# A change to a kernel

A Trainium2 kernel in Tile. Each change is traced through the code before it is run; then its result is given, and at the end why.

## The inputs

From the reference program:

~~~python
D_MODEL = 1024
BATCH = 1
SEQ = 1024
DEPTH = 1
MLA_HEADS = 8
QK_NOPE_DIM = 64
QK_ROPE_DIM = 32
QK_HEAD_DIM = QK_NOPE_DIM + QK_ROPE_DIM
V_HEAD_DIM = 64
Q_LORA_RANK = 384
KV_LORA_RANK = 256
ROPE_THETA = 10000.0
Q_BLOCK = 128
RWKV_HEADS = 8
RWKV_HEAD_DIM = 64
RWKV_DIM = RWKV_HEADS * RWKV_HEAD_DIM
DECAY_LORA = 64
AAA_LORA = 64
GATE_LORA = 128
GN_EPS = RWKV_HEAD_DIM * 1e-5
MLA_COLS = Q_LORA_RANK + KV_LORA_RANK + QK_ROPE_DIM
RWKV_COLS = 3 * RWKV_DIM + DECAY_LORA + AAA_LORA + GATE_LORA
GATE_COLS = 2 * D_MODEL
IN_COLS = MLA_COLS + RWKV_COLS + GATE_COLS
D_FF = 4 * D_MODEL
PLE_DIM = 256
RMS_EPS = 1e-6
kernel_name = "hybrid_mla_rwkv7_gated_block"
_first_inputs = setup_inputs
_narrow_inputs = setup_inputs
~~~

The reference program's inputs, by name, type and shape:

~~~text
x: float32 [1, 1024, 1024]
p: float32 [1, 1, 1024, 256]
positions: int32 [1, 1024]
g_mix: float32 [1, 1024]
w_in: float32 [1, 1024, 4512]
g_q_a: float32 [1, 384]
w_uq: float32 [1, 384, 768]
g_kv_a: float32 [1, 256]
w_ukv: float32 [1, 256, 1024]
w_o_mla: float32 [1, 512, 1024]
mu_rwkv: float32 [1, 1792]
w0: float32 [1, 512]
w2: float32 [1, 64, 512]
a0: float32 [1, 512]
a2: float32 [1, 64, 512]
g2: float32 [1, 128, 512]
k_k: float32 [1, 512]
k_a: float32 [1, 512]
r_k: float32 [1, 8, 64]
ln_x_w: float32 [1, 512]
ln_x_b: float32 [1, 512]
w_o_rwkv: float32 [1, 512, 1024]
w_out: float32 [1, 1024, 1024]
g_ffn: float32 [1, 1024]
w_ffn_up: float32 [1, 1024, 4096]
w_ffn_down: float32 [1, 4096, 1024]
g_ple: float32 [1, 1024]
w_ple_gate: float32 [1, 1024, 1024]
w_ple_proj: float32 [1, 256, 1024]
g_final: float32 [1024]
~~~

## The kernel

This version passes the check below. Parts that the changes do not touch are left out, as marked.

~~~python
import math
from contextlib import ExitStack
import numpy as np
import concourse.bass as bass
import concourse.tile as tile
from concourse import mybir
from concourse.masks import make_identity
from concourse._compat import with_exitstack
F32 = mybir.dt.float32
F32R = mybir.dt.float32r
BF16 = mybir.dt.bfloat16
I32 = mybir.dt.int32
AF = mybir.ActivationFunctionType
ALU = mybir.AluOpType
AX = mybir.AxisListType
PSUM = bass.MemoryType.PSUM
DRAM = bass.MemoryType.DRAM
P = 128
D = 1024
S = 1024
NB = D // P
H = 8
NOPE = 64
ROPE = 32
QKD = NOPE + ROPE
VD = 64
QR = 384
KVR = 256
RD = 512
MLA_COLS = QR + KVR + ROPE
RWKV_COLS = 3 * RD + 256
G0 = MLA_COLS + RWKV_COLS
DFF = 4096
PLE = 256
RMS_EPS = 1e-6
GN_EPS = 64 * 1e-5
EXPH = math.exp(-0.5)
CH = 64
NCH = S // CH
GT = 128
# ... lines 41 to 47 stand in the diff
T_PROJ = 4
EV = 2
ORDER = (0, 1, 2, 3)
V0 = 1
T_LEFT = 60
T_REST = 40
RV0 = 2
def rope_columns():
    f = (np.float32(10000.0) ** (-np.arange(16, dtype=np.float32) / np.float32(16))).astype(np.float32)
    p = np.arange(P)
    cos = p < 96
    sign = np.where(cos | (p % 32 >= 16), 1.0, -1.0)
    return np.stack([f[p % 16], sign, np.where(cos, math.pi / 2, 0.0)], 1).astype(np.float32)
@with_exitstack
def tile_block(
    ctx, tc, x, p, positions, g_mix, w_in, g_q_a, w_uq, g_kv_a, w_ukv, w_o_mla,
    mu_rwkv, w0, w2, a0, a2, g2, k_k, k_a, r_k, ln_x_w, ln_x_b, w_o_rwkv,
    w_out, g_ffn, w_ffn_up, w_ffn_down, g_ple, w_ple_gate, w_ple_proj, g_final, freq, out,
):
    nc = tc.nc
    V, A, T, G = nc.vector, nc.scalar, nc.tensor, nc.gpsimd
    names = iter(range(10**7))
    x, out = x[0], out[0]
    p = p[0, 0]
    w_in, w_uq, w_ukv, w_o_mla = w_in[0], w_uq[0], w_ukv[0], w_o_mla[0]
    w2, a2, g2, w_o_rwkv, w_out = w2[0], a2[0], g2[0], w_o_rwkv[0], w_out[0]
    w_up, w_down, w_pg, w_pp = w_ffn_up[0], w_ffn_down[0], w_ple_gate[0], w_ple_proj[0]
    cp = ctx.enter_context(tc.tile_pool(name="const", bufs=1))
    wp = ctx.enter_context(tc.tile_pool(name="wts", bufs=2))
    psq = {}
    LOH = (slice(0, 64), slice(64, 128))
    dp = ctx.enter_context(tc.tile_pool(name="scratch", bufs=1, space=DRAM))
    def nm(s):
        return f"{s}_{next(names)}"
    def pool(stack, name, space=None):
        kw = {} if space is None else {"space": space}
        return stack.enter_context(tc.tile_pool(name=name, bufs=1, reuse_waits="tile", **kw))
    def psd(shape=(P, 2, 512), s="psd"):
        return psq["p"].tile(list(shape), F32, tag="psd", bufs=psq["nd"], name=nm(s))
    def psa(shape=(P, 512), s="psa"):
        return psq["p"].tile(list(shape), F32, tag="psa", bufs=2, name=nm(s))
    def pss(shape=(P, 2, 512), s="pss"):
        return psq["p"].tile(list(shape), F32, tag="pss", bufs=2, name=nm(s))
    def scratch(shape, s):
        return dp.tile(list(shape), F32, tag=s, name=s)
    p0 = ctx.enter_context(ExitStack())
    psq["p"], psq["nd"] = pool(p0, "ps0", PSUM), 3
    def load_w(W, r0, kb, c0, cw):
        raw = wp.tile([P, kb, cw], F32, tag="wr", bufs=WR, name=nm("wr"))
        nc.sync.dma_start(raw, W[r0:r0 + kb * P, c0:c0 + cw].rearrange("(k q) c -> q k c", q=P))
        return raw
    col = {}
    def load_params(rows, q, name):
# ... lines 101 to 103 left out
        at = 0
        for key, ap, k in rows:
            if key == "r_k":
# ... lines 107 to 109 left out
            q.dma_start(prow[at:at + k], ap)
            col[key] = (pc, at)
            at += k
        return prow, pc, n
    def param_columns(prow, pc, n):
        ps = psa(s="pps")
        T.transpose(out=ps[:, :n], in_=prow, identity=ident[:n, :n])
        V.tensor_copy(pc, ps[:, :n])
    def pcol(name, j=0, n=1):
        pc, at = col[name]
        return pc[:, at + j:at + j + n]
    xst = ctx.enter_context(ExitStack())
    xp = pool(xst, "xslots")
    def xslot(i, dt=F32R, s="xs"):
        return xp.tile([P, S], dt, tag=f"x{i}", name=nm(s))
    s0 = ctx.enter_context(ExitStack())
    tp = pool(s0, "st0")
    def ta(s="ta"):
        return tp.tile([P, S], F32, tag="ta", bufs=13, name=nm(s))
    xts, kraw = [], []
    for tb in range(NB):
        xts.append(ta("xt"))
        nc.sync.dma_start(xts[tb], x[tb * P:(tb + 1) * P, :])
        if tb in (1, 3):
            kraw.append(load_w(w_in, 0, NB, MLA_COLS + RD + len(kraw) * P, P))
    ident = cp.tile([P, P], F32, name="ident")
    make_identity(nc, ident)
# ... lines 137 to 143 left out
    G.memset(cmask, 0.0)
    G.affine_select(out=cmask, in_=cmask, pattern=[[-1, P]], compare_op=ALU.is_ge, fill=NEG, base=0, channel_multiplier=1)
    m_incl = cp.tile([P, CH], F32, name="m_incl")
    m_strict = cp.tile([P, CH], F32, name="m_strict")
    for m, off in ((m_incl, 0), (m_strict, -1)):
        G.memset(m, 1.0)
        for h in range(2):
            r = slice(h * 64, h * 64 + 64)
            G.affine_select(out=m[r], in_=m[r], pattern=[[1, CH]], compare_op=ALU.is_ge, fill=0.0, base=off, channel_multiplier=-1)
# ... lines 153 to 159 left out
    ones = cp.tile([P, P], F32, name="ones")
    V.memset(ones, 1.0)
# ... lines 162 to 164 left out
    def rms_rstd(pool, ss, n, eps, w):
        v = pool.tile([P, w], F32, name=nm("rv"), tag=f"rv{w}")
        s = pool.tile([P, w], F32, name=nm("rs"), tag=f"rs{w}")
        r = pool.tile([P, w], F32, name=nm("rr"), tag=f"rr{w}")
        V.tensor_scalar(v, ss, 1.0 / n, eps, ALU.mult, ALU.add)
        A.activation(s, v, AF.Sqrt)
        V.reciprocal(r, s)
        V.tensor_tensor(s, r, r, ALU.mult)
        V.tensor_tensor(s, s, v, ALU.mult)
        V.tensor_scalar(s, s, -0.5, 1.5, ALU.mult, ALU.add)
        V.tensor_tensor(r, r, s, ALU.mult)
        return r
    def split_w(views, kb, m):
        wh = wp.tile([P, kb, m], F32R, tag="wh", bufs=2, name=nm("wh"))
        wl = wp.tile([P, kb, m], F32R, tag="wl", bufs=2, name=nm("wl"))
        for dst, src in views:
            A.copy(dst(wh), src)
            V.tensor_tensor(dst(wl), src, dst(wh).bitcast(F32), ALU.subtract)
        return wh, wl
    def mm_steps(acc, wh, wl, kb, rh, rl):
        for wt, rr in ((wh, (rh, rl)), (wl, (rh,))):
            for k in range(kb):
                for ri, r in enumerate(rr):
                    for h in range(2):
                        T.matmul(acc[:, h, :], lhsT=wt[:, k, :], rhs=r[k][:, h * 512:h * 512 + 512],
                                 start=wt is wh and k == 0 and ri == 0, stop=wt is wl and k == kb - 1)
                yield 0.43 * len(rr)
    def mm_cols(acc, wh, wl, kb, rh, rl, sl):
        for wt, rr in ((wh, (rh, rl)), (wl, (rh,))):
            for k in range(kb):
                for ri, r in enumerate(rr):
                    T.matmul(acc, lhsT=wt[:, k, :], rhs=r[k][:, sl], start=wt is wh and k == 0 and ri == 0, stop=wt is wl and k == kb - 1)
    def flat(t):
        return t.rearrange("q h c -> q (h c)")
    def dense(W, r0, kb, c0, ncols, rh, rl, evac, chunk=128, m0=0, hold=0, mid=None):
        held = []
        for c in range(c0, c0 + ncols, chunk):
            cw = min(chunk, c0 + ncols - c)
            raw = load_w(W, r0, kb, c, cw)
            for m in range(0, cw, P):
                wh, wl = split_w([(lambda t: t, raw[:, :, m:m + P])], kb, P)
                acc = psd()
                yield from mm_steps(acc, wh, wl, kb, rh, rl)
                held.append((m0 + (c - c0 + m) // P, acc))
                if len(held) == hold:
                    mid()
                if len(held) >= hold:
                    hold = 0
                    for e in held:
                        evac(*e)
                    held = []
    def run(g):
        for _ in g:
            pass
# ... lines 219 to 237 left out
    def col_stats(pool, sq, dst_ps, c):
        for tb in range(NB):
            T.matmul(dst_ps[:, tb * c[1] + c[0]:tb * c[1] + c[0] + 1], lhsT=sq[:, tb * P:(tb + 1) * P], rhs=ones[:, 0:1], start=True, stop=True)
    def bcast_tokens(pool, r, dst, i):
        ps = psa(s="rT")
        T.transpose(out=ps[:NB, :P], in_=r, identity=ident)
# ... lines 244 to 247 left out
    def sumsq_rstd(pool, tot, n, dst, i):
        st = psa(s="st")
        col_stats(pool, tot, st, (0, 1))
        bcast_tokens(pool, rms_rstd(pool, st[:, :NB], n, RMS_EPS, NB), dst, i)
    def add_square(tt, acc, i, b):
        if i == 0:
            acc[0] = tt("ssq")
            A.activation(acc[0], b, AF.Square)
        else:
            t = tt("sq")
            A.activation(t, b, AF.Square)
            V.tensor_tensor(acc[0], acc[0], t, ALU.add)
    def split_act(src, hi, lo, scale=None):
        if scale is None:
            A.copy(hi, src)
            V.tensor_tensor(lo, src, hi.bitcast(F32), ALU.subtract)
        else:
            A.activation(hi, src, AF.Copy, scale=scale)
            V.scalar_tensor_tensor(lo, src, scale, hi.bitcast(F32), ALU.mult, ALU.subtract)
# ... lines 267 to 281 left out
    prj_d = scratch([D, S], "prj_d")
# ... lines 283 to 291 left out
    with s0:
# ... lines 293 to 296 left out
        for q in range(4):
            two = range(2 * q, 2 * q + 2)
# ... lines 299 to 307 left out
            sl = slice(q * 256, q * 256 + 256)
            for f in range(0, NB, 2):
                pt = psa(s="xT")
# ... lines 311 to 334 left out
        ps = psa((P, 4, P), s="selps")
# ... lines 336 to 343 left out
        def evac_k(j, acc):
# ... lines 345 to 351 left out
            for h in range(2):
                hs = slice(h * 512, h * 512 + 512)
# ... lines 354 to 382 left out
        for which in range(3):
            for j in range(4):
                cs = slice(j * P, (j + 1) * P)
# ... lines 386 to 389 left out
                for h in range(2):
                    hs = slice(h * 512, h * 512 + 512)
# ... lines 392 to 427 left out
    with ExitStack() as wk:
# ... lines 429 to 431 left out
        def t4(s="t4"):
            return mp.tile([P, S], F32, tag="t4", bufs=2, name=nm(s))
# ... lines 434 to 453 left out
        def norm_latent(ms, n, g, i):
            rb = te("rb")
# ... lines 456 to 460 left out
        def kpe_raw():
            raw = load_w(w_in, 0, NB, QR + KVR, ROPE)
# ... lines 463 to 516 left out
        with ExitStack() as rg:
            ep = src["early"] = pool(rg, "early")
            def early(g):
                sw, k, a, e1, e2, ah = (t2k(n) for n in ("sw", "k", "a", "e1", "e2", "ah"))
# ... lines 521 to 533 left out
                for c in range(2):
                    ps = psa((P, 4, CH), s="L")
                    for j in range(4):
                        for h in range(2):
                            R = LOH[h]
# ... lines 539 to 543 left out
            def inverse(b):
# ... lines 545 to 548 left out
                X = ep.tile([P, 32, 32], F32, tag="X", bufs=1, name=nm("X"))
# ... lines 550 to 552 left out
                pr = ep.tile([P, 1024], F32, tag="prd", bufs=1, name=nm("prd"))
# ... lines 554 to 597 left out
        with ExitStack() as rg:
            kp = pool(rg, "late")
            def pre(g):
# ... lines 601 to 607 left out
                for h in range(2):
                    R = LOH[h]
# ... lines 610 to 618 left out
                for h in range(2):
                    R = LOH[h]
# ... lines 621 to 629 left out
                st = kp.tile([P, 8, 2, CH], F32, tag="st", bufs=2, name=nm("st"))
# ... lines 631 to 636 left out
                for c in range(2):
                    ar = kp.tile([P, 8, CH], F32, tag="ar", bufs=4, name=nm("ar"))
                    for h in range(2):
                        R, O = LOH[h], LOH[1 - h]
                        ps = psa((P, 4, P), s="sc")
# ... lines 642 to 649 left out
                return kp.tile([P, 2, 4, CH], F32, tag="W", bufs=2, name=nm("W"))
            def chain(ci):
                g, c = divmod(ci, 2)
                G_ = grp[g]
                q3, st, dc, ar = G_["q3"], G_["st"], G_["dc"], G_[c]
# ... lines 655 to 661 left out
                v, W = state["v"], state["W"]
                pv = psa((P, 4, CH), s="vT")
                for j in range(4):
                    for h in range(2):
                        R, O = LOH[h], LOH[1 - h]
# ... lines 667 to 676 left out
                for h in range(2):
                    R = LOH[h]
                    V.tensor_tensor(dt[R], W[R, h], dc[R, c:8:2].unsqueeze(2).to_broadcast([64, 4, CH]), ALU.mult)
                pc_ = psx.tile([P, 2, 4, CH], F32, tag="pc", bufs=1, name=nm("pc"))
                py = psx.tile([P, 4, CH], F32, tag="py", bufs=1, name=nm("py"))
# ... lines 682 to 686 left out
                for j in range(4):
                    for h in range(2):
                        R = LOH[h]
                        T.matmul(py[R, j, :], lhsT=q3[R, 2, 2 * j + c, :], rhs=W[R, h, j, :], start=j == 0, stop=False)
                yield 2
                for j in range(4):
                    for h in range(2):
                        R = LOH[h]
# ... lines 695 to 702 left out
                for h in range(2):
                    R = LOH[h]
# ... lines 705 to 721 left out
            def finish(g, yc, ys):
# ... lines 723 to 726 left out
                pt = psa((P, 4, 2, CH), s="yT")
                for j in range(4):
                    for cc in range(2):
                        for h in range(2):
                            R = LOH[h]
# ... lines 732 to 744 left out
            def recurrence():
                W = new_w()
# ... lines 747 to 763 left out
    with ExitStack() as rg:
        sp = pool(rg, "att")
        scale = QKD**-0.5
        N, R, X = slice(0, 64), slice(64, 96), slice(96, 128)
        def slot(i, dt=F32, s="slot"):
            return sp.tile([P, S], dt, tag=f"s{i}", name=nm(s))
# ... lines 770 to 806 left out
        with ExitStack() as pst:
# ... lines 808 to 822 left out
            def value_weights():
                views = []
                for k in range(2):
                    raw = load_w(w_ukv, k * P, 1, 0, H * 128).rearrange("q o (h c) -> q (o h) c", c=128)
# ... lines 827 to 831 left out
            def values(b0, b1, ps):
                for tb in range(b0, b1):
                    acc = ps()
                    n = 0
                    for k in range(2):
                        for a, b in ((ch, wv[0]), (cl, wv[0]), (ch, wv[1])):
                            T.matmul(acc, lhsT=a[k][:, tb * P:(tb + 1) * P], rhs=b[:, k, :], start=n == 0, stop=n == 5)
                            n += 1
                    A.copy(vt[tb // 2][:, tb % 2, :], acc)
# ... lines 841 to 843 left out
            def keys(h, ps):
                rv = load_w(w_ukv, 0, 2, h * P, 256).rearrange("q k (h c) -> q k h c", c=128)
                wh, wl = split_w([(lambda t, i=i: t[:, :, i * 64:i * 64 + 64], rv[:, :, i, 0:64]) for i in range(2)], 2, P)
                for b in range(2):
                    bs = slice(b * 512, b * 512 + 512)
                    acc = ps("kn")
                    mm_cols(acc, wh, wl, 2, ch, cl, bs)
                    for i in range(2):
                        k = kt[(h + i) % 4]
                        split_act(acc[i * 64:i * 64 + 64], k[0][N, bs], k[1][N, bs])
                    yield 1.3
            def queries(h, ps):
                if h % 2 == 0:
                    raw = wp.tile([P, 3, 2 * QKD], F32, tag="wr", bufs=WR, name=nm("uq"))
                    nc.sync.dma_start(raw, w_uq[:, h * QKD:(h + 2) * QKD].rearrange("(k q) c -> q k c", q=P))
                    uq[0] = raw
# ... lines 860 to 863 left out
                for b in range(2):
                    bs = slice(b * 512, b * 512 + 512)
                    acc = ps("qp")
                    mm_cols(acc, wh, wl, 3, qh, ql, bs)
                    split_act(acc[N], q[0][N, bs], q[1][N, bs], scale)
                    t1 = sp.tile([P, 512], F32, tag="t1", bufs=1, name=nm("t1"))
                    t2 = sp.tile([P, 512], F32, tag="t2", bufs=1, name=nm("t2"))
                    V.scalar_tensor_tensor(t1[R], acc[R], scale, tab[R, bs], ALU.mult, ALU.mult)
                    V.scalar_tensor_tensor(t2[R], acc[X], scale, tab[X, bs], ALU.mult, ALU.mult)
                    G.tensor_tensor(t1[R], t1[R], t2[R], ALU.add)
                    A.copy(q[0][R, bs], t1[R])
                    G.tensor_tensor(q[1][R, bs], t1[R], q[0][R, bs].bitcast(F32), ALU.subtract)
# ... lines 876 to 878 left out
            run(weave([(main, T_REST), (prep, 20)]))
            kt = [(xslot(8 + 2 * i, F32R, "kh"), xslot(9 + 2 * i, F32R, "kl")) for i in range(4)]
            split_act(kpe[0][R], kt[0][0][R], kt[0][1][R])
            A.copy(kt[1][0][R], kt[0][0][R])
            V.tensor_copy(kt[1][1][R], kt[0][1][R])
            run(keys(0, psv))
            run(values(V0, NB, psa_v))
            for i in range(2, 4):
                for a in range(2):
                    G.dma_start(kt[i][a][R], kt[0][a][R])
        pa = pool(rg, "psC", PSUM)
# ... lines 890 to 897 left out
        def front(h, q2):
            (qh_, ql_), (kh_, kl_) = qt[h], kt[h % 4]
            prs = []
            for i in range(2):
# ... lines 902 to 906 left out
                qs = slice(qb * P, (qb + 1) * P)
                sc = pa.tile([P, 2, 512], F32, tag="pss", bufs=2, name=nm("s"))
                for pi in range(pieces):
                    ks = slice(pi * w, pi * w + wc)
                    lastp = pi == pieces - 1
                    T.matmul(sc[:, pi, :wc], lhsT=qh_[0:96, qs], rhs=kh_[0:96, ks], start=True, stop=False)
                    T.matmul(sc[:, pi, :wc], lhsT=qh_[0:96, qs], rhs=kl_[0:96, ks], start=False, stop=False)
                    T.matmul(sc[:, pi, :wc], lhsT=ql_[0:96, qs], rhs=kh_[0:96, ks], start=False, stop=not lastp)
                    if lastp:
                        T.matmul(sc[:, pi, w - P:w], lhsT=identb, rhs=cmask, start=False, stop=True)
                nmx = sp.tile([P, 1], F32, tag="nmx", bufs=4, name=nm("nmx"))
                V.tensor_reduce(nmx, sc[:, :pieces, :w], AX.XY, ALU.max, negate=True)
                pr_t = slot((10, 11, 14, 15)[state["pr"] % 4], F32, "prob")
                state["pr"] += 1
                rs = sp.tile([P, 1], F32, tag="rs", bufs=4, name=nm("rs"))
                A.activation(pr_t[:, :n].rearrange("q (a b) -> q a b", a=pieces), sc[:, :pieces, :w], AF.Exp, bias=nmx, accum_out=rs)
                ri = sp.tile([P, 1], F32, tag="ri", bufs=4, name=nm("ri"))
                V.reciprocal(ri, rs)
                V.tensor_scalar(pr_t[:, :n], pr_t[:, :n], ri, None, ALU.mult)
                prs.append(pr_t)
                yield 0.17 * (qb + 1) + 0.1
            state["back"] = (h, q2, prs)
        def back(h, q2, prs):
            pr, hr = h // 2, slice(h % 2 * 64, h % 2 * 64 + 64)
            if h % 2 == 0 and q2 == ORDER[0]:
                oh[pr], ol[pr] = xslot(pr, F32R, "oh"), xslot(4 + pr, F32R, "ol")
            pts = []
            for i in range(2):
                qb = 2 * q2 + i
                pT = slot(12 + i, F32, "probT")
                for g in range((qb + 4) // 4):
                    nb = min(4, qb + 1 - 4 * g)
                    tp_ = ps1("pT", 2, "pT")
                    for b in range(nb):
                        T.transpose(out=tp_[:, b * P:(b + 1) * P], in_=prs[i][:, (4 * g + b) * P:(4 * g + b + 1) * P], identity=ident)
                    state["ev"] += 1
                    if state["ev"] % EV:
                        A.copy(pT[:, g * 512:g * 512 + nb * P], tp_[:, :nb * P])
                    else:
                        V.tensor_copy(pT[:, g * 512:g * 512 + nb * P], tp_[:, :nb * P])
                pts.append(pT)
                yield 0.1 * (qb + 1)
            po = ps1("po", 1, "po")
            for kb in range(2 * q2 + 2):
                for i in range(2):
                    qb = 2 * q2 + i
                    if kb <= qb:
                        T.matmul(po[i * 64:i * 64 + 64, 0:P], lhsT=vt[kb // 2][:, kb % 2, h * 64:h * 64 + 64],
                                 rhs=pts[i][:, kb * P:(kb + 1) * P], start=kb == 0, stop=kb == qb)
            for i in range(2):
                qb = 2 * q2 + i
                qs = slice(qb * P, (qb + 1) * P)
                split_act(po[i * 64:i * 64 + 64, 0:P], oh[pr][hr, qs], ol[pr][hr, qs])
# ... lines 960 to 966 left out
        state = {"pr": 0, "ev": 0, "back": None}
        for h in range(H):
            streams = [(attend(h), 12.0)]
            if h + 1 < H:
                streams.append((project(h + 1), T_PROJ))
            run(weave(streams))
        run(back(*state["back"]))
    with ExitStack() as rg:
        rp = pool(rg, "res")
        psd_stack = rg.enter_context(ExitStack())
        psq["p"], psq["nd"] = pool(psd_stack, "psD", PSUM), 3
        tmp = {}
        def t4(s="t4"):
            return tmp["p"].tile([P, S], F32, tag="t4", bufs=3, name=nm(s))
        def aslot(i, dt=F32R, s="as"):
            return rp.tile([P, S], dt, tag=f"a{i}", name=nm(s))
        def rslot(i, s):
            return rp.tile([P, S], F32, tag=f"r{i}", name=nm(s))
        mg = ExitStack()
        tmp["p"] = pool(mg, "mergetmp")
        def gate(m, acc, dst):
            t = t4("gate")
            nc.sync.dma_start(t, gate_d[m * P:(m + 1) * P, :])
            A.activation(t, t, AF.Sigmoid)
            V.tensor_tensor(dst, flat(acc), t, ALU.mult)
        bh, bl = [aslot(8 + i, F32R, "bh") for i in range(4)], [aslot(12 + i, F32R, "bl") for i in range(4)]
        for i in range(4):
            G.dma_start(bh[i], yb_d[0, i * P:(i + 1) * P, :])
            G.dma_start(bl[i], yb_d[1, i * P:(i + 1) * P, :])
        res = [rslot(i, "res") for i in range(NB)]
        run(dense(w_o_rwkv, 0, 4, 0, D, bh, bl, lambda m, acc: gate(8 + m, acc, res[m]), chunk=256))
        mh, ml = {}, {}
        def evac_a(m, acc):
            t = t4("mix")
            gate(m, acc, t)
            V.tensor_tensor(t, t, res[m], ALU.add)
            mh[m], ml[m] = aslot(2 * m, F32R, "mh"), aslot(2 * m + 1, F32R, "ml")
            split_act(t, mh[m], ml[m])
        run(dense(w_o_mla, 0, 4, 0, D, oh, ol, evac_a, chunk=256))
        for h in range(2):
            xts = []
            for i in range(4):
                xt = xslot(8 + h * 4 + i, F32, "xr")
                nc.sync.dma_start(xt, x[(h * 4 + i) * P:(h * 4 + i + 1) * P, :])
                xts.append(xt)
            for f in range(NB):
                pt = psa(s="xT")
# ... lines 1014 to 1023 stand in the diff
            for h in range(2):
                pt = psa(s="pT")
                for i in range(4):
# ... lines 1027 to 1045 stand in the diff
        def block(b, s):
            ts = []
            for at in range(4):
                kind, i = bslots[4 * b + at]
                ts.append((xslot if kind == "x" else aslot)(i, F32R, s).rearrange("q (j t) -> q j t", j=2))
            blocks[b] = (ts[:2], ts[2:])
# ... lines 1052 to 1076 stand in the diff
        AHEAD = 3
        count = [0]
        def split_product(src):
            tag = ("wh", "wl")[count[0] % 2]
            count[0] += 1
# ... lines 1082 to 1166 stand in the diff
                if i not in hid:
                    hid[i] = rslot(4 * (n % 2) + i, "hid").rearrange("q (a t) -> q a t", a=2)
                return hid[i]
            def relu2(h):
                A.activation(h, h, AF.Relu)
# ... lines 1172 to 1178 stand in the diff
                elif key == "p2":
                    V.tensor_tensor(h11, acc, h11, ALU.add)
                    relu2(h11)
# ... lines 1182 to 1209 stand in the diff
        def hidden_block(c, b):
            new = []
# ... lines 1212 to 1224 stand in the diff
            return (xslot if kind == "x" else aslot)(i, dt, s)
        def down_pair(c, mp):
# ... lines 1227 to 1282 stand in the diff
            prj[m] = xslot(12 + m, F32, "prj") if m < 4 else aslot(8 + m, F32, "prj")
            nc.sync.dma_start(prj[m], prj_d[m * P:(m + 1) * P, :])
        tot = aslot(9, F32, "tot")
        def evac_ple(m, acc, sl=slice(0, S)):
            r_ = res[m][:, sl]
            t = t4("pg")[:, sl]
            V.tensor_tensor(t, acc, rb2[:, sl], ALU.mult)
            A.activation(t, t, AF.Sigmoid)
            V.tensor_tensor(t, t, prj[m][:, sl], ALU.mult)
            V.tensor_tensor(r_, r_, t, ALU.add)
            if m == 0:
                A.activation(tot[:, sl], r_, AF.Square)
            else:
                t = t4("sqf")[:, sl]
                A.activation(t, r_, AF.Square)
                V.tensor_tensor(tot[:, sl], tot[:, sl], t, ALU.add)
# ... lines 1299 to 1305 stand in the diff
            raw = load_w(w_pg, 0, NB, m * P, P)
            wts[m] = [WG[2 * i + a](F32R, "wg").rearrange("q (k c) -> q k c", c=P) for a in range(2)]
            split_act(raw, *wts[m])
        rstd = {}
        def half_unit(m, h):
            acc = psq["p"].tile([P, 512], F32, tag="pb", bufs=6, name=nm("pb"))
            sl = slice(h * 512, h * 512 + 512)
            mm_cols(acc, *wts[m], NB, gh, gl, sl)
            evac_ple(m, acc, sl)
        def half_stats(h):
            st = psa(s="stf")
            for i in range(4):
                tb = h * 4 + i
                T.matmul(st[:, i:i + 1], lhsT=tot[:, tb * P:(tb + 1) * P], rhs=ones[:, 0:1], start=True, stop=True)
            rstd[h] = rms_rstd(rp, st[:, :4], D, RMS_EPS, 4)
        def finish(tb):
            o = xslot(12 + tb % 4, F32, "o")
            r = rstd[tb // 4][:, tb % 4:tb % 4 + 1]
            for g in range(2):
                acc = psq["p"].tile([P, 512], F32, tag="pb", bufs=6, name=nm("fin"))
                for i in range(4):
                    T.transpose(out=acc[:, i * P:(i + 1) * P], in_=res[g * 4 + i][:, tb * P:(tb + 1) * P], identity=ident)
                if g:
                    A.activation(o[:, 512:], acc, AF.Copy, scale=r)
                else:
                    V.tensor_scalar(o[:, :512], acc, r, None, ALU.mult)
            nc.sync.dma_start(out[tb * P:(tb + 1) * P, :], o)
        psd_stack.close()
        psq["p"] = pool(rg, "psE", PSUM)
        for m in range(FULL, NB):
            half_unit(m, 0)
        half_unit(FULL, 1)
        half_stats(0)
# ... lines 1339 to 1345 left out
        for tb in range(4, NB):
# ... lines 1347 to 1351 left out
def kernel(**inputs):
# ... lines 1353 to 1359 left out
    for name in _INS:
        a = _np.ascontiguousarray(inputs[name])
        arrays[f"in_{name}_dram"] = a
        args.append(nc.dram_tensor(f"in_{name}_dram", a.shape, _mybir.dt.from_np(a.dtype), kind="ExternalInput").ap())
    fr = rope_columns()
    arrays["in_freq_dram"] = fr
    args.append(nc.dram_tensor("in_freq_dram", fr.shape, _mybir.dt.from_np(fr.dtype), kind="ExternalInput").ap())
    for i, (shape, dtype) in enumerate(_OUTS):
        dt = _mybir.dt.from_np(_np.dtype(dtype))
        args.append(nc.dram_tensor(f"out_{i}_dram", shape, dt, kind="ExternalOutput").ap())
# ... lines 1370 to 1374 left out
~~~

## The check

Each version is built for the chip and then run in the instruction-level simulator with its race detector on. The run must end, and the outputs must be finite and agree with the reference within bounds. A version can fail by a data race, a semaphore race, a deadlock, NaN or inf, wrong values, a read of memory that it has not written, or a refusal by the build. The simulator fills memory that was never written with NaN and refuses most reads of bytes that still belong to an earlier tile. Tile gives a tile its slot at its first write; tiles of one tag take their slots in the order in which the code first writes them, while other ready work may be reordered; a deadlock over slots is found when the kernel is built.

## Change 1, to the kernel above

~~~diff
--- before.py
+++ after.py
@@ -41,7 +41,7 @@
 NG = S // GT
 MAGIC = 1.5 * 2.0**23
 NEG = -1e30
-WR = 3
+WR = 5
 T_EARLY = 203
 T_LATE = 600
 T_MAIN = 306
@@ -1014,10 +1014,10 @@
                 for i, xt in enumerate(xts):
                     T.transpose(out=pt[:, i * P:(i + 1) * P], in_=xt[:, f * P:(f + 1) * P], identity=ident)
                 A.copy(res[f][:, h * 512:h * 512 + 512], pt)
-        ph, pl = [xslot(8 + i, F32R, "ph") for i in range(2)], [xslot(10 + i, F32R, "pl") for i in range(2)]
+        ph, pl = [xslot(12 + i, F32R, "ph") for i in range(2)], [xslot(14 + i, F32R, "pl") for i in range(2)]
         pins = []
         for h in range(2):
-            pin = xslot(12 + h, F32, "pin").rearrange("q (b c) -> q b c", b=4)
+            pin = xslot(4 + h, F32, "pin").rearrange("q (b c) -> q b c", b=4)
             nc.sync.dma_start(pin, p[h * 512:h * 512 + 512].rearrange("(b q) c -> q b c", q=P))
             pins.append(pin)
         for f in range(2):
@@ -1027,19 +1027,33 @@
                     T.transpose(out=pt[:, i * P:(i + 1) * P], in_=pins[h][:, i, f * P:(f + 1) * P], identity=ident)
                 sl = slice(h * 512, h * 512 + 512)
                 split_act(pt, ph[f][:, sl], pl[f][:, sl])
+        pwh, pwl = [], []
+        for k in range(2):
+            raw = xslot(2 + k, F32, "pw")
+            nc.sync.dma_start(raw, w_pp[k * P:(k + 1) * P, :])
+            pwh.append(xslot(4 + k, F32R, "pwh"))
+            pwl.append(xslot(6 + k, F32R, "pwl"))
+            split_act(raw, pwh[k], pwl[k])
         ssq, ssq2, gh, gl = {}, {}, {}, {}
         def evac_out(m, acc):
             V.tensor_tensor(res[m], flat(acc), res[m], ALU.add)
             nc.sync.dma_start(res_d[m * P:(m + 1) * P, :], res[m])
             add_square(t4, ssq, m, res[m])
         run(dense(w_out, 0, NB, 0, D, mh, ml, evac_out))
-        rb = rp.tile([P, S], F32, name="rb")
-        sumsq_rstd(rp, ssq[0], D, rb, 2)
-        def evac_proj(m, acc):
-            t = t4("prj")
-            A.copy(t, flat(acc))
-            nc.sync.dma_start(prj_d[m * P:(m + 1) * P, :], t)
-        run(dense(w_pp, 0, 2, 0, D, ph, pl, evac_proj, chunk=512))
+        def row_sums_rstd(tot, n, dst):
+            st = psa(s="st")
+            col_stats(rp, tot, st, (0, 1))
+            r = rms_rstd(rp, st[:, :NB], n, RMS_EPS, NB)
+            dg = t4("dg")
+            V.tensor_tensor(dg.rearrange("q (b t) -> q b t", t=P), ident.unsqueeze(1).to_broadcast([P, NB, P]),
+                            r.unsqueeze(2).to_broadcast([P, NB, P]), ALU.mult)
+            for h in range(2):
+                hs = slice(h * 512, h * 512 + 512)
+                pt = psa(s="rb")
+                T.matmul(pt, lhsT=ones, rhs=dg[:, hs], start=True, stop=True)
+                A.copy(dst[:, hs], pt)
+        rb = aslot(11, F32, "rb")
+        row_sums_rstd(ssq[0], D, rb)
         B11, B21, B22, T1, T2, T3, T4 = range(7)
         bslots = [("x", i) for i in (*range(8), *range(12, 16))] + [("a", i) for i in range(16)]
         blocks = {}
@@ -1052,25 +1066,26 @@
             return blocks[b]
         def part(b, lo, j):
             return blocks[b][lo][j // 2][:, j % 2, :]
-        def load_pair(W, r0, c0):
+        def load_half(W, r0, c0, h):
             v = W[r0:r0 + 1024, c0:c0 + 256].rearrange("(j h q) c -> h q j c", h=2, q=P)
-            out = []
-            for h in range(2):
-                raw = wp.tile([P, 4, 256], F32, tag="wr", bufs=WR, name=nm("wr"))
-                nc.sync.dma_start(raw, v[h])
-                out.append(raw)
-            return out
-        sslot = [[8, 10], [9, 11]]
-        def pair_weights(raw, n):
-            k1, k2 = raw
-            a11, a21, a12, a22 = k1[:, :, 0:P], k1[:, :, P:256], k2[:, :, 0:P], k2[:, :, P:256]
-            t = [xslot(sslot[i][n % 2], F32, "sw").rearrange("q (a j c) -> q a j c", a=2, j=4) for i in range(2)]
-            s1, s2, s3, s4 = t[0][:, 0], t[1][:, 0], t[0][:, 1], t[1][:, 1]
-            G.tensor_tensor(s1, a21, a22, ALU.add)
-            G.tensor_tensor(s2, s1, a11, ALU.subtract)
-            G.tensor_tensor(s3, a11, a21, ALU.subtract)
-            G.tensor_tensor(s4, a12, s2, ALU.subtract)
-            return dict(p1=a11, p2=a12, p3=s4, p4=a22, p5=s1, p6=s2, p7=s3)
+            raw = wp.tile([P, 4, 256], F32, tag="wr", bufs=WR, name=nm("wr"))
+            nc.sync.dma_start(raw, v[h])
+            return raw
+        def duo_weights(raws):
+            t = [xslot(8 + i, F32, "sw").rearrange("q (a j c) -> q a j c", a=2, j=4) for i in range(4)]
+            al, sl = [], []
+            for n, (k1, k2) in enumerate(raws):
+                al.append((k1[:, :, 0:P], k1[:, :, P:256], k2[:, :, 0:P], k2[:, :, P:256]))
+                sl.append([t[i][:, n] for i in range(4)])
+            for (a11, a21, a12, a22), (s1, s2, s3, s4) in zip(al, sl):
+                G.tensor_tensor(s1, a21, a22, ALU.add)
+            for (a11, a21, a12, a22), (s1, s2, s3, s4) in zip(al, sl):
+                G.tensor_tensor(s2, s1, a11, ALU.subtract)
+            for (a11, a21, a12, a22), (s1, s2, s3, s4) in zip(al, sl):
+                G.tensor_tensor(s3, a11, a21, ALU.subtract)
+            for (a11, a21, a12, a22), (s1, s2, s3, s4) in zip(al, sl):
+                G.tensor_tensor(s4, a12, s2, ALU.subtract)
+            return [dict(p1=a[0], p2=a[2], p3=s[3], p4=a[3], p5=s[0], p6=s[1], p7=s[2]) for a, s in zip(al, sl)]
         PRODUCT = dict(p1=(B11, "X", True), p2=(B21, "Z", True), p3=(B22, "Y", False), p4=(T4, "X", False),
                        p5=(T1, "Y", True), p6=(T2, "X", False), p7=(T3, "X", False))
         LAST = {"X": "p4", "Y": "p3", "Z": "p2"}
@@ -1082,85 +1097,122 @@
             w = wp.tile([P, 2, 4, P], F32R, tag=tag, bufs=2, name=nm("sw"))
             split_act(src, w[:, 0], w[:, 1])
             return w
-        todo = []
+        todo, ready = [], {}
+        SEQ = ("p1", "p5", "p2", "p6", "p7", "p3", "p4")
         def stream(pairs):
-            order = [(n, key) for key in ("p1", "p5", "p2", "p6", "p7", "p4", "p3") for n in range(2)]
-            for n in range(2, len(pairs) + 1):
-                for key, at in (("p1", n), ("p4", n - 1), ("p5", n), ("p3", n - 1), ("p6", n), ("p2", n), ("p7", n)):
-                    if 2 <= at < len(pairs):
-                        order.append((at, key))
-            raws, lefts, split = {}, {}, {}
-            def need(at):
-                if at < len(pairs) and at not in raws:
-                    raws[at] = load_pair(*pairs[at]["w"])
+            order = [(d + n, key) for d in range(0, len(pairs), 2) for key in SEQ for n in range(2)]
+            raws, lefts, split, accs = {}, {}, {}, {}
+            credit = 0.0
+            def load(d, n, h):
+                if 2 * d + n < len(pairs):
+                    raws[2 * d + n, h] = load_half(*pairs[2 * d + n]["w"], h)
+            def sums(d):
+                if 2 * d < len(pairs):
+                    two = (2 * d, 2 * d + 1)
+                    lefts.update(zip(two, duo_weights([[raws.pop((at, h)) for h in range(2)] for at in two])))
             def prepare(i):
                 if i < len(order):
                     at, key = order[i]
-                    if at not in lefts:
-                        need(at)
-                        lefts[at] = pair_weights(raws[at], at)
-                        need(at + 1)
                     split[i] = split_product(lefts[at][key])
+            def ensure(i):
+                if i < len(order):
+                    f = ready.pop(PRODUCT[order[i][1]][0], None)
+                    if f:
+                        f()
+            for n in range(2):
+                for h in range(2):
+                    load(0, n, h)
+            sums(0)
+            yield
+            ensure(0)
             for i in range(AHEAD):
                 prepare(i)
-            accs = {}
             for i, (at, key) in enumerate(order):
+                d, pos = divmod(i, 14)
+                ensure(i + 2)
+                if pos == 2:
+                    load(d + 1, 0, 1)
+                if pos == 3:
+                    load(d + 1, 0, 0)
+                    load(d + 1, 1, 0)
+                if pos == 10:
+                    load(d + 1, 1, 1)
+                    sums(d + 1)
+                prepare(i + AHEAD)
                 pr = pairs[at]
-                prepare(i + AHEAD)
                 b, bank, start = PRODUCT[key]
                 if start:
-                    accs[at, bank] = psq["p"].tile([P, 512], F32, tag=f"ps{bank}", bufs=2, name=nm(f"ps{bank}"))
+                    accs[at, bank] = psq["p"].tile([P, 512], F32, tag=f"ps{bank}", bufs=3 if bank == "X" else 2, name=nm(f"ps{bank}"))
                 acc, w = accs[at, bank], split.pop(i)
                 steps = [(wl_, j, xl_) for wl_, xs in ((0, (0, 1)), (1, (0,))) for j in range(4) for xl_ in xs]
                 for s, (wl_, j, xl_) in enumerate(steps):
                     T.matmul(acc, lhsT=w[:, wl_, j, :], rhs=part(b, xl_, j), start=start and s == 0,
                              stop=key == LAST[bank] and s == len(steps) - 1, skip_group_check=True)
-                pr["evac"](key, acc, accs.get((at, "Y")))
+                pr["evac"](key, acc)
                 if "after" in pr:
                     pr["after"](key)
-                if todo:
+                credit = min(credit + PACE, 1.0)
+                if todo and credit >= 1.0:
                     todo.pop(0)()
-                if key == LAST[bank]:
-                    del accs[at, bank]
-        mg.close()
-        psd_stack.close()
-        psf = rg.enter_context(ExitStack())
-        psq["p"] = pool(psf, "psF", PSUM)
+                    credit -= 1.0
+        PACE = 0.64
         ff = ExitStack()
-        sp = pool(ff, "ffn")
+        def mixer_pool():
+            if "ffn" not in tmp:
+                mg.close()
+                tmp["ffn"] = pool(ff, "ffn")
+            return tmp["ffn"]
         H0, H1 = slice(0, 512), slice(512, 1024)
         def norm(f):
             V.scalar_tensor_tensor(res[f], res[f], pcol("g_ffn", f), rb, ALU.mult, ALU.mult)
         def put(b, j, src):
             split_act(src, part(b, 0, j), part(b, 1, j))
-        tt = [xslot(12 + i, F32, "bt").rearrange("q (a t) -> q a t", a=2) for i in range(4)]
-        t1, t3 = [tt[j // 2][:, j % 2] for j in range(4)], [tt[2 + j // 2][:, j % 2] for j in range(4)]
-        for b in (B11, T1, T2, B21, T3, T4):
-            block(b, "xb")
         def put2(b, src):
             for a in range(2):
                 split_act(src[a], blocks[b][0][a], blocks[b][1][a])
-        for j in range(4):
-            norm(2 * j)
-            put(B11, j, res[2 * j][:, H0])
-        for j in range(4):
-            V.tensor_tensor(t1[j], res[2 * j][:, H1], res[2 * j][:, H0], ALU.subtract)
-        put2(T1, tt[:2])
-        for j in range(4):
-            norm(2 * j + 1)
-            put(B21, j, res[2 * j + 1][:, H0])
-        for j in range(4):
-            V.tensor_tensor(t1[j], res[2 * j + 1][:, H1], t1[j], ALU.subtract)
-        put2(T2, tt[:2])
-        for j in range(4):
-            V.tensor_tensor(t3[j], res[2 * j + 1][:, H1], res[2 * j][:, H1], ALU.subtract)
-        put2(T3, tt[2:])
-        for j in range(4):
-            V.tensor_tensor(t1[j], res[2 * j + 1][:, H0], t1[j], ALU.subtract)
-        put2(T4, tt[:2])
-        block(B22, "xb")
-        for j in range(4):
-            put(B22, j, res[2 * j + 1][:, H1])
+        tt = []
+        def t2(s):
+            return t4(s).rearrange("q (a t) -> q a t", a=2)
+        def make_b11():
+            block(B11, "xb")
+            for j in range(4):
+                norm(2 * j)
+                put(B11, j, res[2 * j][:, H0])
+        def make_t1():
+            block(T1, "xb")
+            tt.extend(t2("bt") for _ in range(2))
+            for j in range(4):
+                V.tensor_tensor(tt[j // 2][:, j % 2], res[2 * j][:, H1], res[2 * j][:, H0], ALU.subtract)
+            put2(T1, tt)
+        def make_b21():
+            block(B21, "xb")
+            for j in range(4):
+                norm(2 * j + 1)
+                put(B21, j, res[2 * j + 1][:, H0])
+        def make_t2():
+            block(T2, "xb")
+            for j in range(4):
+                t = tt[j // 2][:, j % 2]
+                V.tensor_tensor(t, res[2 * j + 1][:, H1], t, ALU.subtract)
+            put2(T2, tt)
+        def make_t3():
+            block(T3, "xb")
+            for a in range(2):
+                t = t2("bt")
+                for j in range(2 * a, 2 * a + 2):
+                    V.tensor_tensor(t[:, j % 2], res[2 * j + 1][:, H1], res[2 * j][:, H1], ALU.subtract)
+                split_act(t, blocks[T3][0][a], blocks[T3][1][a])
+        def make_b22():
+            block(B22, "xb")
+            for j in range(4):
+                put(B22, j, res[2 * j + 1][:, H1])
+        def make_t4():
+            block(T4, "xb")
+            for j in range(4):
+                t = tt[j // 2][:, j % 2]
+                V.tensor_tensor(t, res[2 * j + 1][:, H0], t, ALU.subtract)
+            put2(T4, tt)
+        ready.update({B11: make_b11, T1: make_t1, B21: make_b21, T2: make_t2, T3: make_t3, B22: make_b22, T4: make_t4})
         def up_pair(n):
             hid = {}
             def out(i):
@@ -1172,7 +1224,7 @@
                 A.activation(h, h, AF.Square)
             def store(b, t):
                 nc.sync.dma_start(hid_d[n, b], t)
-            def evac(key, acc, y):
+            def evac(key, acc):
                 h11, h12 = (out(0)[:, i] for i in range(2))
                 if key == "p1":
                     A.copy(h11, acc)
@@ -1182,28 +1234,28 @@
                     store(B11, h11)
                 elif key == "p6":
                     A.copy(h12, acc)
+                elif key == "p5":
+                    A.copy(out(1)[:, 1], acc)
                 elif key == "p7":
                     h22 = out(1)[:, 1]
-                    A.copy(h22, acc)
-                    V.tensor_tensor(h22, y, h22, ALU.add)
+                    V.tensor_tensor(h22, acc, h22, ALU.add)
                     relu2(h22)
                     store(B22, h22)
-                elif key == "p4":
-                    h21 = out(1)[:, 0]
-                    A.activation(h21, acc, AF.Relu)
-                    A.activation(h21, h21, AF.Square)
-                    store(B21, h21)
                 elif key == "p3":
                     V.tensor_tensor(h12, acc, h12, ALU.add)
                     relu2(h12)
-                    h21, h22 = (out(1)[:, i] for i in range(2))
-                    a, b = out(2), out(3)
+                    h22, a, b = out(1)[:, 1], out(2), out(3)
                     V.tensor_tensor(a[:, 0], h12, h11, ALU.subtract)
                     store(T1, a[:, 0])
                     V.tensor_tensor(b[:, 0], h22, a[:, 0], ALU.subtract)
                     store(T2, b[:, 0])
                     V.tensor_tensor(a[:, 1], h22, h12, ALU.subtract)
                     store(T3, a[:, 1])
+                elif key == "p4":
+                    h21, b = out(1)[:, 0], out(3)
+                    A.activation(h21, acc, AF.Relu)
+                    A.activation(h21, h21, AF.Square)
+                    store(B21, h21)
                     V.tensor_tensor(b[:, 1], h21, b[:, 0], ALU.subtract)
                     store(T4, b[:, 1])
             return evac
@@ -1212,13 +1264,14 @@
             def half(a):
                 if not new:
                     new.extend(block(b, "hb"))
-                raw = sp.tile([P, 2, 512], F32, tag="braw", bufs=3, name=nm("braw"))
+                raw = mixer_pool().tile([P, 2, 512], F32, tag="braw", bufs=3, name=nm("braw"))
                 nc.sync.dma_start(raw, hid_d[4 * c + 2 * a:4 * c + 2 * a + 2, b].rearrange("j q t -> q j t"))
                 split_act(raw, new[0][a], new[1][a])
             todo.extend((lambda: half(0), lambda: half(1)))
+        RES = (0, 1, 4, 5, 2, 3, 6, 7)
         def res_load(ms):
             for m in ms:
-                res[m] = rslot(m, "res")
+                res[m] = rslot(RES[m], "res")
                 nc.sync.dma_start(res[m], res_d[m * P:(m + 1) * P, :])
         def bslot(b, at, dt, s):
             kind, i = bslots[4 * b + at]
@@ -1227,56 +1280,70 @@
             a, b = 2 * mp, 2 * mp + 1
             def plus(dst, acc):
                 V.tensor_tensor(dst, acc, dst, ALU.add)
-            def evac(key, acc, y):
+            def evac(key, acc):
                 if key in ("p1", "p2"):
                     plus(res[a][:, H0], acc)
-                elif key == "p6":
+                elif key in ("p6", "p3"):
                     plus(res[a][:, H1], acc)
-                elif key == "p7":
+                elif key in ("p5", "p7"):
                     plus(res[b][:, H1], acc)
-                    plus(res[b][:, H1], y)
                 elif key == "p4":
                     plus(res[b][:, H0], acc)
-                elif key == "p3":
-                    plus(res[a][:, H1], acc)
             return evac
         def refill(c):
             def after(key):
                 hidden_block(c, PRODUCT[key][0])
-                if c == 0 and key == "p2":
-                    res_load(range(4))
                 if c == 0 and key == "p3":
-                    res_load(range(4, 8))
+                    res_load((0, 2))
+                if c == 0 and key == "p4":
+                    res_load((1, 3, 4, 5, 6, 7))
             return after
         GS = (B11, B11, T1, T1, T2, T2, B21, B21)
         def final(m):
             gh[m], gl[m] = (bslot(GS[m], 2 * (m % 2) + i, F32R, "g") for i in range(2))
             split_act(res[m], gh[m], gl[m], pcol("g_ple", m))
         def square(m):
-            add_square(lambda s: aslot(10 if s == "ssq" else 11, F32, s), ssq2, m, res[m])
-        def closing(key):
-            at = PRODUCT[key][0]
-            for m in range(6):
-                if GS[m] == at:
-                    final(m)
-            if at == T3:
-                for m in range(6):
-                    square(m)
-            if key == "p3":
-                for m in (7, 6):
+            add_square(lambda s: mixer_pool().tile([P, S], F32, tag="braw", bufs=3, name=nm(s)), ssq2, m, res[m])
+        CLOSE = dict(p1=(0, 1), p5=(2, 3))
+        def closing(n):
+            def after(key):
+                ms = (6 + 0 if n else 4,) if key == "p3" else (7 if n else 5,) if key == "p4" else CLOSE.get(key, ()) if n else ()
+                for m in ms:
                     final(m)
                     square(m)
+            return after
         pairs = [dict(w=(w_up, 0, n * 256), evac=up_pair(n)) for n in range(16)]
         pairs[-1]["after"] = refill(0)
         for c in range(4):
             pairs += [dict(w=(w_down, c * 1024, mp * 256), evac=down_pair(c, mp)) for mp in range(4)]
-            pairs[-1]["after"] = refill(c + 1) if c < 3 else closing
-        stream(pairs)
-        ff.close()
+            if c < 3:
+                pairs[-1]["after"] = refill(c + 1)
+            else:
+                pairs[-2]["after"], pairs[-1]["after"] = closing(0), closing(1)
+        mixer = stream(pairs)
+        next(mixer)
+        for m in range(NB):
+            acc = psd()
+            cs = slice(m * P, (m + 1) * P)
+            for i, (wt, xt) in enumerate([(w, x_) for w, xs in ((pwh, (ph, pl)), (pwl, (ph,))) for x_ in xs]):
+                for k in range(2):
+                    for h in range(2):
+                        T.matmul(acc[:, h, :], lhsT=wt[k][:, cs], rhs=xt[k][:, h * 512:h * 512 + 512],
+                                 start=i == 0 and k == 0, stop=i == 2 and k == 1)
+            t = aslot(12 + m % 4, F32, "prj")
+            A.copy(t, flat(acc))
+            nc.sync.dma_start(prj_d[m * P:(m + 1) * P, :], t)
+        psd_stack.close()
+        psf = rg.enter_context(ExitStack())
+        psq["p"] = pool(psf, "psF", PSUM)
+        run(mixer)
         psf.close()
         psd_stack = rg.enter_context(ExitStack())
         psq["p"], psq["nd"] = pool(psd_stack, "psG", PSUM), 3
-        tmp["p"] = pool(rg, "pletmp")
+        def ple_stats():
+            sumsq_rstd(rp, ssq2[0], D, rb2, 3)
+            ff.close()
+            tmp["p"] = pool(rg, "pletmp")
         rb2 = aslot(8, F32, "rb2")
         prj = {}
         for m in range(NB):
@@ -1299,7 +1366,7 @@
             A.activation(r_, r_, AF.Copy, scale=pcol("g_fin", m))
         FULL = 5
         run(dense(w_pg, 0, NB, 0, FULL * P, gh, gl, lambda m, acc: evac_ple(m, flat(acc)), hold=2,
-                  mid=lambda: sumsq_rstd(rp, ssq2[0], D, rb2, 3)))
+                  mid=ple_stats))
         wts = {}
         WG = [lambda dt, s, i=i: (xslot if i < 12 else aslot)(i if i < 12 else i - 2, dt, s) for i in range(8, 14)]
         for i, m in enumerate(range(FULL, NB)):
~~~

### Trace

1. The hunks, in the diff's order.
- `WR = 3` becomes 5: tag `wr` in pool `wts` grows by two slots.
- `ph`, `pl` move to x12..x15, and `pin` moves to x4, x5.
- `w_pp` is loaded to x2, x3 and split to x4..x7. `evac_proj` goes. `rb` moves to a11 and is filled by `row_sums_rstd`.
- `load_pair` and `pair_weights` become `load_half` and `duo_weights`, with sums in x8..x11.
- `stream` is rewritten: duos of 14 steps, `ready`, `todo` with `credit`, and `psX` with 3 buffers.
- The blocks are built lazily by `make_*`, with temporaries in tag `t4`.
- The evacuations of `up_pair` and `down_pair` are reordered. `braw` comes from `mixer_pool()`, and `res` uses `RES`.
- `closing(n)`, the projection loop between `next(mixer)` and `run(mixer)`, and `ple_stats` are new.

2. x slots. `oh`, `ol` (x0..x7) are last read by the `w_o_mla` product, and `xr` (x8..x15) by the transposes into `res`. `pins` in x4, x5 are read by the `pT` transposes before `pwh` takes those slots. `pw` in x2, x3 is read by `split_act` before B11 takes x0..x3. B11 is built by `ensure(0)`, which comes after the `yield`, so the projection reads `pwh`, `pwl` and `ph` before B21 and B22 replace them. This closes at the bare `yield` after `sums(0)`.

3. `rb` in a11. T3 owns a8..a11. Is `rb` still needed when T3 is made? `norm` runs in `make_b11` and `make_b21`. `SEQ` gives p1, p5, p2, p6, p7, so B21 is made before T3. `rb` is filled by `T.matmul(pt, lhsT=ones, rhs=dg[:, hs], ...)`: the rows of `dg` are diagonal blocks scaled by r, so each output row holds r for every token. Values and order close.

4. PSUM. psF needs 3 X + 2 Y + 2 Z = 7 banks of 8. The projection uses psD's `psd` before `psd_stack.close()`, and `next(mixer)` allocates no PSUM. Bank X of a pair collects p1, p6, p7, p4, and Y collects p5, p3. p5 is copied into h22, then p7 adds X; p3 adds Y to h12; p4 reads X. The sums equal the old ones. The Trainium skill's PSUM page allows a synchronised read in the middle of a group. Each group opens its own bank with `start`, so no other group's bits are cleared. This closes.

5. `wr` slots, duo 0. Four raws are live; position 2 loads the fifth. Position 3 loads two more, for which the two k1 raws are free: `a11` for p1 was split in the first prepares, and the sums are done. Position 10 loads `(d + 1, 1, 1)`. `prepare(12)`, issued at i = 9, was the last read of pair 0's k2, so one slot comes free. `sums(d + 1)` rewrites x8..x11; the last sum needed from them, p3 = s4, is order 10 and 11, prepared at i = 7 and 8. No cycle is found.

6. `t4` with 3 buffers. `tt` holds two until T4, and T3's two `bt` tiles use the third in turn. The slots come from a free pool, and the first `bt` is fully read by its `split_act` before the second is written. This closes without a cycle.

7. Space. `wts` = 5·4096 + 2·4096 + 2·4096 = 36864 bytes. `xslots` = 16·4096 = 65536. `res` = 16·4096 + 8·4096 = 98304 for its `a` and `r` slots. `mergetmp` (or `ffn`, or `pletmp`) = 12288. The total of these slots is 212992, exactly 208 KiB, before the constants and the small tiles of `rp`; `ident`, `ones`, `m_incl` and `m_strict` alone are 1536 bytes. The Trainium skill's SBUF page puts the usable size at about 208 KiB after a 16 KiB DMA scratch. The old sum was 208896 plus constants and small tiles. The lines that set up `nc` (1353 to 1359) and several constants are left out, so the exact limit is not printed. This remains a serious possibility of a refusal, not a settled one.

8. Refill pace. Does every hidden block get written before its product reads it? `pairs[-1]["after"]` is on n = 1, so its keys fall on odd positions: p1 at 1, p5 at 3, p2 at 5, p6 at 7, p7 at 9, p3 at 11, p4 at 13. Each appends two halves, 14 in all. The lines are `credit = min(credit + PACE, 1.0)` and `if todo and credit >= 1.0`, then `credit -= 1.0`. Before the last up duo `todo` is empty, so credit sits at 1.0.

Local step 1: credit min(1.64, 1.0) = 1.0, pop, 0. Step 2: 0.64, no pop. Step 3: min(1.28, 1.0) = 1.0, pop, 0. The cap discards 0.28 each time, so the real rate is one pop in two steps, not 0.64. Pop k is at step 2k − 1.

9. Pops against uses; the next duo starts at local step 14.
- B11: pops 1 and 3, used at 14.
- T1: pops 5 and 7, used at 16.
- B21: pops 9 and 11, used at 18.
- T2: pops 13 and 15, used at 20.
- T3: pops 17 and 19, used at 22.
- B22: pops 21 and 23, used at 24.
- T4: pops 25 and 27, used at 26.

The last row does not close.

10. T4 in real numbers. The last up duo begins at order index 98, and the down stream at 112. At i = 123 the 13th pop runs `half(0)`: `new.extend(block(b, "hb"))` replaces `blocks[T4]` with four fresh tiles, and only `new[0][0]` and `new[1][0]` are written. At i = 124, key p4 of pair 16, the matmuls read `part(b, xl_, j)` for j = 0..3, and j = 2, 3 select `blocks[T4][lo][1]`. Those two tiles have no writer yet. After the matmuls credit is 0.64, so nothing is popped; `half(1)` is emitted only at i = 125.

Could `ensure` rescue it? `ready.pop(T4, None)` already gave its function in the first duo, so it returns None. Could the scheduler move the write forward? The read precedes the write in program order, so no dependency makes the read wait for that write. The suspicion is confirmed for tags a13 and a15.

11. Remaining places. The last duo: B11 is free after p1 of n = 1, T1 after p5, T2 after p6, and B21 after p2. `final(4)` follows p3 of pair mp = 2, when `res[4]` has p1, p2, p6 and p3. `final(5)` and `final(7)` follow p4. `square(0)` comes first, so `acc[0]` exists. `ple_stats` reads `ssq2[0]` before `ff.close()` and sets `tmp["p"]` before any `evac_ple`. These close.

12. Weighing. The read of the second half of the T4 tiles before any write follows from Python's own emission order and holds on every schedule. The space sum is very near the limit, but it rests on left-out setup and constants. The forecast is therefore a read of tiles never written, at the first p4 product of the down projection; a build refusal for space is the next most likely outcome.

Verdict before the run: it reads memory that it has not written, or goes out of bounds (chance of passing: 4 in 100).

### Result

The version read memory that it had not written, or went out of bounds.

~~~text
RuntimeError: Attempt to read data for sbuf tensor hb_2112_12723 (id: 1592) accessed memory that's potentially conflicting with
  - xb_1773_10237 (line 982, id: 1301)
~~~

## Trying a fix

Step 10, resting on steps 8 and 9, found this fault. Its numbers tie in: `hb_2112_12723` is likely a half of the refilled T4 read before `half(1)` writes it, and `xb_1773_10237` (line 982) the first T4 tile, whose bytes it should inherit.

~~~diff
--- before.py
+++ after.py
@@ -1152,5 +1152,5 @@
                 if "after" in pr:
                     pr["after"](key)
-                credit = min(credit + PACE, 1.0)
+                credit = min(credit + PACE, 2.0)
                 if todo and credit >= 1.0:
                     todo.pop(0)()
~~~

With the cap at 2.0 no fraction is lost while refills are queued. The 14 pops fall at local steps 1, 2, 3, 5, 6, 8, 9, 11, 12, 14, 16, 17, 19 and 20, so T4 is whole before step 26 and every earlier block before its use. No tile or byte is added. The `braw` slots and tile releases meet a changed order, a small deadlock risk; a fault in `closing` or `ple_stats` may still be hidden. Chance of passing: 83 in 100.

The patched version passed the check.

The run confirms that raising the cap to 2.0 cures the order of writes and reads, and the check found neither a deadlock nor a later fault; the patched version was not run on a chip. The forecast's "no fraction is lost while refills are queued" is false at local step 1, where 2.64 is cut to 2.0; the 14 listed pop steps are right. The patch gives up no part of the change. The p4 matmuls of the first down duo now come after `half(1)` in program order, so they wait for its writes.

## Why change 1 failed

The deciding rule comes from the code and the check: both halves of a block must be emitted before the first matmuls that read it, because a read issued before its write does not wait for it. Before the change, `if todo:` popped one half in every step, with no credit, which kept the refills ahead of their uses.

By the code a chip would be harmed too (not run): in p4 of pairs 16 and 17, half of T4's contraction would likely use the old normalised-input block, giving wrong sums.

The trace in hindsight. The forecast was right. Steps 8 to 10 decided it: their pop table and the indices 98, 112, 123, 124 and 125 recount correctly.

One slip: step 8's "discards 0.28 each time" fails at local step 1, where 1.64 is cut to 1.0 and 0.64 is lost. The pop steps are unaffected.

Step 7 rested on left-out set-up lines. Its 212992 bytes recount correctly for the large slots, without the small tiles of `rp`. The failing version reached the simulator and the patched version passed with the same allocation, so space did not stop the build, although with the constants the total exceeds the skill page's approximate 208 KiB.

To carry over. Where a change feeds block writes through a paced queue, count the pops against the first use of every block, the last one included, and check whether a cap on the credit drops the fraction that the stated pace relies on.
